# A change to a kernel

A Trainium2 kernel in raw Bass. Each change is traced through the code before it is run; then its result is given, and at the end why.

## The inputs

From the reference program:

~~~python
D_MODEL = 1024
BATCH = 1
SEQ = 512
DEPTH = 2
CONV_GROUPS = 8
CONV_GROUP_DIM = 64
CONV_DIM = CONV_GROUPS * CONV_GROUP_DIM
CONV_WIDTH = 3
GLA_HEADS = 4
GLA_DK = 64
GLA_DV = 128
GLA_RANK = 16
GLA_TAU = 16.0
GLA_CHUNK = 64
SWA_HEADS = 8
SWA_KV_HEADS = 2
SWA_HEAD_DIM = 64
SWA_WINDOW = 128
SWA_BLOCK = 128
ROPE_THETA = 500000.0
ROPE_DIM = SWA_HEAD_DIM // 4
N_BRANCHES = 3
BRANCH_WIDTH = 512
D_FF = 4 * D_MODEL
NORM_EPS = 1e-6
SPLITS = (CONV_DIM, CONV_DIM, CONV_DIM,
          GLA_HEADS * GLA_DK, GLA_HEADS * GLA_DK, GLA_HEADS * GLA_DV, GLA_HEADS * GLA_DV, GLA_RANK,
          SWA_HEADS * SWA_HEAD_DIM, SWA_KV_HEADS * SWA_HEAD_DIM, SWA_KV_HEADS * SWA_HEAD_DIM,
          N_BRANCHES * D_MODEL)
N_IN = sum(SPLITS)
kernel_name = "hybrid_conv_gla_swa_parallel_gated"
_drawn_inputs = setup_inputs
def setup_inputs(seed: int = 0) -> dict:
    key = jax.random.key(seed)
    ks = jax.random.split(key, 20)
    f32 = jnp.float32
    nrm = lambda k, shape, scale: jax.random.normal(k, shape, f32) * scale
    x = jax.random.normal(ks[0], (BATCH, SEQ, D_MODEL), f32)
    positions = jnp.broadcast_to(jnp.arange(SEQ, dtype=jnp.int32)[None, :], (BATCH, SEQ))
    return {
        "x": x,
        "positions": positions,
        "norm1_w": 1.0 + nrm(ks[1], (DEPTH, D_MODEL), 0.02),
        "w_in": nrm(ks[2], (DEPTH, D_MODEL, N_IN), D_MODEL ** -0.5),
        "conv_w": nrm(ks[3], (DEPTH, CONV_WIDTH, CONV_DIM), CONV_WIDTH ** -0.5),
        "conv_b": nrm(ks[4], (DEPTH, CONV_DIM), 0.02),
        "gla_wa2": nrm(ks[5], (DEPTH, GLA_RANK, GLA_HEADS * GLA_DK), GLA_RANK ** -0.5),
        "gla_ba": nrm(ks[6], (DEPTH, GLA_HEADS * GLA_DK), 0.1),
        "gla_onorm_w": 1.0 + nrm(ks[7], (DEPTH, GLA_DV), 0.02),
        "q_norm_w": 1.0 + nrm(ks[8], (DEPTH, SWA_HEAD_DIM), 0.02),
        "k_norm_w": 1.0 + nrm(ks[9], (DEPTH, SWA_HEAD_DIM), 0.02),
        "sinks": nrm(ks[10], (DEPTH, SWA_HEADS), 0.5),
        "w_branch": nrm(ks[11], (DEPTH, N_BRANCHES, BRANCH_WIDTH, D_MODEL), BRANCH_WIDTH ** -0.5),
        "w_o": nrm(ks[12], (DEPTH, D_MODEL, D_MODEL), D_MODEL ** -0.5),
        "norm2_w": 1.0 + nrm(ks[13], (DEPTH, D_MODEL), 0.02),
        "w_up": nrm(ks[14], (DEPTH, D_MODEL, D_FF), D_MODEL ** -0.5),
        "w_down": nrm(ks[15], (DEPTH, D_FF, D_MODEL), D_FF ** -0.5),
    }
def setup_inputs(seed=0):
    import zlib
    import numpy as np
    out = dict(_drawn_inputs(seed))
    spreads = {}
    factors = {'conv_b': 4.375,
     'gla_ba': 2.973,
     'gla_onorm_w': 6.801,
     'q_norm_w': 8.0,
     'k_norm_w': 8.0,
     'sinks': 56.848}
    for name, (base, spread) in spreads.items():
        noise = np.random.default_rng([zlib.crc32(name.encode()), seed]).standard_normal(out[name].shape)
        drawn = base * np.exp(spread * noise) if base else spread * noise
        out[name] = __import__('jax').numpy.asarray(drawn.astype(out[name].dtype))
    for name, factor in factors.items():
        out[name] = (out[name] * factor).astype(out[name].dtype)
    return out
~~~

## The kernel

This version passes the check below. Parts that the changes do not touch are left out, as marked.

~~~python
import concourse.bass as bass
from concourse import mybir
from contextlib import ExitStack
import numpy as np
D_MODEL, SEQ, DEPTH = 1024, 512, 2
P = 128
KT = D_MODEL // P
TT = SEQ // P
CONV_DIM, GLA_HEADS, GLA_DK, GLA_DV, GLA_RANK, GLA_CHUNK = 512, 4, 64, 128, 16, 64
SWA_HEADS, SWA_KV, SWA_DIM = 8, 2, 64
N_BRANCH, BRANCH_W, D_FF = 3, 512, 4096
BK = BRANCH_W // P
# ... lines 13 to 54 left out
PE_ORDER = """gq0.0 gq1.0 UT0 UT1 gk0.0 UT2 UT3 gk1.0 gq0.1 gq1.1 NROW gk0.1 gk1.1 kva0 kva1 kva2 kva3 sq0.012 AT sq0.3 sq1.0 ZA
sq1.123 sq2 sq3 gv0 gv1.01 KT0 gv1.23 gv2 gv3.012 KT1 ATT0 gv3.3 KD QT0 gr0.0 ATT1 QT1 gr0.1 QT2 gr0.2 SC0 QT3 gr0.3
gr1.01 SC1 KV0 gr1.23 PT0 gr2.01 KV1 PV0 gr2.23 gr3.0 PT1 SC2 gr3.12 SC3 gr3.3 GO0 cx0.0 GO1 PV1 cx0.1 cx1.0 PT2 cx1.1
# ... lines 58 to 73 stand in the diff
up22 up23 dn28 dn29 dn30 dn31 dn32 dn33 dn34 dn35 dn36 dn37 dn38 dn39 dn40 dn41 up24 up25 up26 up27 up28 up29 up30
up31 dn42 dn43 dn44 dn45 dn46 dn47 dn48 dn49 dn50 dn51 dn52 dn53 UT4 UT5 UT6 UT7 dn54 dn55""".split()
ACT_LATE = """+wo3 +wo4 +wo5 wc0 +wo6 wc1 wc2 +wo7 wc3 +wo8 wc4 wh1 +wo9 wh2 wc5 +wo10 wh3 +wo11 +wo12 +wo13 +up0 V0 V1 V2 V3 +up1
sq0 V4 +up2 +up3 sq2 sq1 V5 V6 sq3 V7 rl0 hh0 +up4 rl1 rl2 rl3 +up5 hh1 +up6 +up7 hh2 hh3 rl4 dh0 rl5 +dn0 hh4 +dn1
# ... lines 78 to 98 left out
for _u in PROJ + GATES + [u for u in MLP if u.startswith("up")]:
    _kind, _i = step_of(_u)
# ... lines 101 to 107 left out
ACC_BANKS = {}
for _u in LAYER:
    _kind, _i = step_of(_u)
    if _kind in TOKEN_KINDS:
# ... lines 112 to 122 left out
    elif _kind in ("gq", "gk"):
# ... lines 124 to 136 left out
FILL = {}
def add_fills(layer, words):
    for word in words:
        FILL[layer, word] = len(FILL)
for _l in range(DEPTH):
    for _word in PE_ORDER:
        _name = pieces_of(_word)[0]
        _kind, _i = step_of(_name)
        if _name in UNIT or (_kind == "UT" and _l == 0):
# ... lines 146 to 153 stand in the diff
    if _l < DEPTH - 1:
        add_fills(_l + 1, [f"UT{k}" for k in range(KT // 2, KT)])
X_TILES = [(0, 1), (2, 1), (1, 1), (3, 1), (0, 0), (1, 0), (2, 0), (3, 0)]
X_RIGHT = TT
PC = dict(cw=0, cb=12, ba=16, on=18, qn=19, kn=19 + SWA_DIM, sink=19 + 2 * SWA_DIM)
# ... lines 159 to 165 stand in the diff
PI_1, PI_2 = 6.28125, 0.001934051513671875
PI_3 = TWO_PI - PI_1 - PI_2
ROUND = 1.5 * 2.0 ** 23
def hybrid_trunk(nc, x, x_cols, positions, params, w_in, gla_wa2, w_branch, w_o, w_up, w_down, norms, consts, gmask, out):
    f32, f32r, i32 = mybir.dt.float32, mybir.dt.float32r, mybir.dt.int32
    ALU, ACT, AX = mybir.AluOpType, mybir.ActivationFunctionType, mybir.AxisListType
    ctx = ExitStack()
    with ctx:
        TILE = 2048
        BASE = -(-nc.sbuf_base // 64) * 64
        def at(name, tile, shape, dt=f32, extra=0):
            return nc.alloc_sbuf_tensor_at(name, [P] + shape, dt, offset=BASE + tile * TILE + extra)
# ... lines 178 to 205 left out
              (at("mixed_s1_lo", 72, [BK, SEQ], f32r)[:, :, 2 * P:], at("mixed_s1_hi", 56, [BK, SEQ], f32r)[:, :, 2 * P:])]
        m11, m12, m21, m22 = (mixed[:, BK * half:BK * half + BK, 2 * P * row:2 * P * row + 2 * P] for row in range(2) for half in range(2))
        mixed_diff = at("mixed_diff", 92, [BK, 2 * P])[:]
# ... lines 209 to 215 stand in the diff
        vd = at("swa_v", 90, [TT, SWA_KV, SWA_DIM])
        pT = at("probs_keys", 91, [2, 4, P])
        th = [at(f"gla_gate_tanh{i}", (93, 98)[i], [SEQ]) for i in range(2)]
# ... lines 219 to 239 left out
        def after(name, shape, dt=f32):
            nonlocal o
            t = nc.alloc_sbuf_tensor_at(name, [P] + shape, dt, offset=BASE + o)
            o += -(-4 * int(np.prod(shape)) // 64) * 64
# ... lines 244 to 249 stand in the diff
        raw_ga = after("raw_ga", [KT, GLA_RANK])
        small = after("small", [64])
        nw = after("norm_weights", [2 * DEPTH * KT])
        stat = after("stat", [3, TT * HEADS_Q])
        stat_i = after("stat_bits", [TT * HEADS_Q], i32)
# ... lines 255 to 265 left out
        sso = after("squares_o_sums", [TT, GLA_HEADS])
        fo = after("factors_o", [TT, GLA_HEADS])
        xss = after("squares_x_sums", [TT])
        rsq2 = after("rsqrt_tokens_mlp_sq", [TT])
        rsq2_minus = after("rsqrt_tokens_mlp_sq_minus", [TT])
# ... lines 271 to 277 stand in the diff
        bank = [ctx.enter_context(nc.psum_tensor(f"bank{i}", [P, SEQ], f32)) for i in range(4)]
        def sem(name):
            return ctx.enter_context(nc.semaphore(name))
        in_full, masks_full, pos_full, gm_full, nw_full, par_full, out_full = map(
            sem, "in_full masks_full pos_full gm_full nw_full par_full out_full".split())
        x_full = [sem(f"x_full{i}") for i in range(TT)]
        x_right = [sem(f"x_right{i}") for i in range(TT)]
        xc_full = [sem(f"x_columns_full{i}") for i in range(KT)]
        raw_full = [sem(f"raw_full{i}") for i in range(2)]
        raw_free = [sem(f"raw_free{i}") for i in range(2)]
        down_full = [sem(f"down_full{i}") for i in range(PAIRS)]
        down_free = [sem(f"down_free{i}") for i in range(PAIRS)]
        sum_3_full = [sem(f"sum_3_full{i}") for i in range(PAIRS)]
        sum_1_full = [sem(f"sum_1_full{i}") for i in range(PAIRS)]
        again_full = [sem(f"again_full{i}") for i in range(PAIRS)]
        sum_2_full = [sem(f"sum_2_full{i}") for i in range(PAIRS)]
        sum_4_full = [sem(f"sum_4_full{i}") for i in range(PAIRS)]
        acc_free = [sem(f"acc_free{i}") for i in range(4)]
        bank_free = [sem(f"bank_free{i}") for i in range(4)]
        (par_free, hi_done, lo_done, unit_done, tile_done, bank_full, ready0, rs_ready, a_ready, ga_ready,
# ... lines 298 to 313 stand in the diff
        def ahead(l, u):
            n = unit_at(l, u) + AHEAD
            return (n // UNITS, LAYER[n % UNITS]) if n < DEPTH * UNITS else None
# ... lines 317 to 357 left out
        def tile_ready(engine, l, key, t):
            banks = ACC_BANKS[key]
            if t < len(banks) - 1:
                engine.wait_ge(tile_done, l * TILES + TILE_OF[key] + t + 1)
            elif len(banks) == TT:
                engine.wait_ge(unit_done, unit_at(l, key + "3") + 1 + UNIT_CREDIT)
            else:
                kind = {"w": "wo", "p": "dn"}[key[0]]
                engine.wait_ge(unit_done, unit_at(l, f"{kind}{2 * int(key[1:]) + 1}") + 1 + UNIT_CREDIT)
# ... lines 367 to 371 left out
        def _(sp):
            sp.dma_start(cst[:, 0:CC["scan"]], consts[:, 0:CC["scan"]]).then_inc(in_full, 16)
# ... lines 374 to 392 left out
            sp.dma_start(raw[0][:, KT // 2:, :], rows(w_in, 0, KT // 2 * P, KT // 2, COL["gq"], SLAB_COLS)).then_inc(first_full, 16)
# ... lines 394 to 398 left out
            for l in range(DEPTH):
# ... lines 400 to 421 left out
                for g in range(N_BRANCH):
                    for half in range(2):
                        if g == 1:
                            blocks_in(0, half, w_o[l])
                        first = 8 * g + 4 * half
# ... lines 427 to 451 left out
        def _(pe):
            pe.sem_inc(unit_done, UNIT_CREDIT)
            pe.wait_ge(ready0, 1)
            def open_bank(l, name):
                f = FILL[l, name]
                pe.wait_ge(bank_free[f % 4], f // 4 + 1)
                return bank[f % 4]
# ... lines 459 to 485 left out
            def token_unit(l, u, left_h, left_l, tiles=range(TT), ready=None, ready_at=None):
# ... lines 487 to 493 left out
                for t in tiles:
# ... lines 495 to 497 left out
                    for row in range(2):
                        k = 2 * part + row
                        to = acc[t][:, 0:cols]
# ... lines 501 to 507 left out
            def product(l, u, tiles):
                kind, number = step_of(u)
                pair, i = number % 2, use_of(l, u)[1]
                key = f"{'w' if kind == 'wo' else 'p'}{number // 2}"
                n = l * QUARTERS + number // 14
                h, lo = wh_rows[unit_at(l, u) % SPLIT], wl_rows[unit_at(l, u) % SPLIT]
                if tiles[0] == 0:
# ... lines 515 to 519 left out
                    else:
                        ready, first = ((hid_ready, 8 * n), (hid_ready, 8 * n + 4), (sums_ready, 4 * n), (sums_ready, 4 * n),
                                        (diff_ready, 4 * n), (sums_ready, 4 * n), (hid_ready, 8 * n + 4))[i]
                        pe.wait_ge(ready, first + 2 * pair + 2)
                for t in tiles:
                    if pair == 0:
                        open_acc(l, key, t)
                    to = acc[ACC_BANKS[key][t]]
# ... lines 528 to 563 left out
            for l in range(DEPTH):
                for step in PE_ORDER if l else PE_FIRST + PE_ORDER[PE_ORDER.index("kva0"):]:
# ... lines 566 to 586 left out
                    elif kind == "ZA":
                        for pair in range(2):
                            b = open_bank(l, word + "ab"[pair])
                            pe.wait_ge(ga_ready, l + 1)
                            nc.tensor.matmul(b[:], wa2[:, pair * P:(pair + 1) * P], gaT[0:GLA_RANK, :],
                                             start=True, stop=True).then_inc(bank_full, 1)
                    elif kind in ("KD", "QT"):
# ... lines 594 to 599 left out
                        last.then_inc(bank_full, 1)
                    elif kind == "KT":
# ... lines 602 to 605 left out
                        last.then_inc(bank_full, 1)
                    elif kind == "ATT":
                        both = [open_bank(l, word + half) for half in "ab"]
                        pe.wait_ge(gla_qk, l * 2 + i + 1)
                        for t in range(TT):
                            for odd, c in ((0, 0), (1, 1), (0, 1), (1, 0)):
# ... lines 612 to 615 left out
                                if t == TT - 1 and odd != c:
                                    last.then_inc(bank_full, 1)
                    elif kind == "KV":
# ... lines 619 to 621 left out
                        for t in (3, 0, 1, 2):
                            for odd, h in ((0, 0), (1, 1), (0, 1), (1, 0)):
# ... lines 624 to 630 left out
                                if t == 2 and odd != h:
                                    last.then_inc(bank_full, 1)
                    elif kind == "GO":
# ... lines 634 to 643 left out
                        for c in range(4 * i, 4 * i + 4):
                            to = slice(GLA_CHUNK * (c % 2), GLA_CHUNK * (c % 2 + 1))
                            for pair in range(2 if c else 0):
                                at_o = slice((c // 2 % 2 * 2 + pair) * P, (c // 2 % 2 * 2 + pair + 1) * P)
                                for odd in range(2):
# ... lines 649 to 653 left out
                                    if c % 4 == 3 and pair == 1:
                                        last.then_inc(bank_full, 1)
                    elif kind == "YT":
# ... lines 657 to 660 left out
                        last.then_inc(bank_full, 1)
                    elif kind == "SC":
# ... lines 663 to 665 left out
                        first = 0 if n else P
                        for j in range(2):
                            for odd in range(2):
                                r = SWA_DIM * odd
                                last = nc.tensor.matmul(
                                    both[odd][:, j * 2 * P + first:(j + 1) * 2 * P],
                                    sq[r:r + SWA_DIM, 2 * half + j, n * P:(n + 1) * P],
                                    kd[r:r + SWA_DIM, (n - 1) * P + first:(n + 1) * P], start=True, stop=True)
                                if j == 1:
# ... lines 675 to 685 stand in the diff
                        def weighted(kv, cur):
                            r = SWA_DIM * kv
# ... lines 688 to 698 stand in the diff
                def gates(g, first):
                    for half in range(2):
                        for kind, i in gate_steps(g, half):
                            if kind == "gate":
                                if i >= first:
# ... lines 704 to 714 left out
                for step in PE_LATE:
                    word, pieces = pieces_of(step)
                    kind, i = step_of(word)
                    if kind == "V":
                        if i < KT // 2:
                            pe.wait_ge(x_left_added, 32 * (l + 1))
# ... lines 721 to 725 left out
                    elif l < DEPTH - 1:
                        transposed_x(l + 1, word, x_upd, 16 * l + 8 + X_RIGHT)
        @block.scalar
        def _(act):
            act.dma_start(nw[:], norms).then_inc(nw_full, 16)
# ... lines 731 to 737 stand in the diff
                return bank[f % 4], bank_free[f % 4]
            def split_high(l, u):
                if step_of(u)[0] in BLOCK_KINDS:
# ... lines 741 to 752 left out
                nc.scalar.activation(split_view(True, u, l), raw_view(u), ACT.Copy).then_inc(hi_done, 1)
# ... lines 754 to 756 left out
            def norm_high(l, name, second):
# ... lines 758 to 764 left out
                nc.scalar.activation(uh[:, k, :], b[:], ACT.Copy, scale=nw[:, col:col + 1]).then_inc(u_hi, 1)
# ... lines 766 to 769 left out
            def sum_high(l, i):
                act.wait_ge(ws_val, l * 4 + (4 if i else 1))
                nc.scalar.activation(ws[i][1], ws_sum[i], ACT.Copy, scale=0.5).then_inc(ws_hi, 1)
            act.wait_ge(ready0, 1)
            nc.scalar.activation(junk[:, 0:1], zero_col, ACT.Sin)
            act.wait_ge(angle_ready, 1)
            nc.scalar.activation(sin8[:], angle[:, 0], ACT.Sin)
            nc.scalar.activation(angle[:, 2], angle[:, 0], ACT.Sin, scale=0.5).then_inc(sines_ready, 1)
            def first_high(u, k):
                return nc.scalar.activation(split_view(True, u)[:, k], raw_view(u)[:, k], ACT.Copy)
            act.wait_ge(first_full, 16)
            first_high("gq0", slice(KT // 2, KT)).then_inc(first_hi, 1)
# ... lines 782 to 784 left out
            first_high("gq1", slice(KT // 2, KT)).then_inc(first_hi, 1)
            for k in range(KT // 2):
                if k == KT // 2 - 1:
                    act.wait_ge(raw_full[0], 16)
                    first_high("gq0", slice(0, KT // 2)).then_inc(hi_done, 1)
                norm_high(0, f"UT{k}", 0)
            first_high("gq1", slice(0, KT // 2)).then_inc(hi_done, 1)
            split_high(0, "gk0")
            for l in range(DEPTH):
                for word in ACT_ORDER:
# ... lines 795 to 800 left out
                    elif kind == "ss":
                        if l:
                            act.wait_ge(x_upd, 16 * (l - 1) + 8 + max(X_TILES.index((i, half)) for half in range(2)) + 1)
# ... lines 804 to 823 left out
                    elif kind == "gv":
                        a, free = tile_ready(act, l, "gv", i)
                        nc.scalar.activation(vt[:, i, :], a[:], ACT.Copy, scale=rst[:, i:i + 1]).then_inc(free, 1)
# ... lines 827 to 832 left out
                    elif kind == "gate":
                        act.wait_ge(gate_scaled, l * 24 + i + 1)
                        nc.scalar.activation(gt[:, i, :], gt[:, i, :], ACT.Tanh, scale=0.5).then_inc(gate_ready, 1)
                    elif kind == "cb":
                        act.wait_ge(conv_val, l * 4 + i + 1)
                        nc.scalar.activation(yh[:, i, :], conv[i % 2][:], ACT.Copy).then_inc(conv_hi, 1)
# ... lines 839 to 851 left out
                    elif kind == "ZB":
# ... lines 853 to 856 left out
                        nc.scalar.activation(gb[:], b_end[:], ACT.Exp, scale=-1.0 / 16).then_inc(gla_exps, 1)
                    elif kind == "KT":
                        b, free = filled(l, word)
                        nc.scalar.activation(kendT[:, i].rearrange("p t n -> p (t n)"), b[:], ACT.Copy).then_inc(free, 1)
                        nc.scalar.drain().then_inc(kendT_ready, 1)
                    elif kind in ("KD", "QT"):
                        b, free = filled(l, word)
                        nc.scalar.activation(kd[:] if kind == "KD" else sq[:, i, :], b[:], ACT.Copy).then_inc(free, 1)
                        nc.scalar.drain().then_inc(qT_ready, 1)
                    elif kind == "GO":
                        if i:
                            act.wait_ge(yo_summed, l * 4 + 2)
                        for odd in range(2):
                            b, free = filled(l, word + "ab"[odd])
                            o4 = b[:].rearrange("p (t k n) -> p t k n", t=2, k=2)
                            nc.scalar.activation(yo[i][:, :, odd::2, :], o4, ACT.Copy)
                            nc.scalar.activation(sqo[odd][:], o4, ACT.Square).then_inc(free, 1)
                            nc.scalar.drain().then_inc(yo_sq, 1)
                    elif kind == "YT":
                        b, _ = filled(l, word)
# ... lines 877 to 900 stand in the diff
                        for odd in range(2):
                            r = slice(SWA_DIM * odd, SWA_DIM * (odd + 1))
                            last = nc.scalar.activation(
                                yh[r, 8 + 2 * half:10 + 2 * half, n * P:(n + 1) * P],
                                b[r, 2 * odd * P:(2 * odd + 2) * P].rearrange("p (j c) -> p j c", j=2), ACT.Copy)
                        last.then_inc(pv_hi, 1)
                for g in range(N_BRANCH):
                    for half in range(2):
                        for kind, i in gate_steps(g, half):
                            if kind == "gate" and i >= 4:
                                split_ahead(l, f"gate{i}")
                                act.wait_ge(gate_scaled, l * 24 + i + 1)
                                nc.scalar.activation(gt[:, i % 4, :], gt[:, i % 4, :], ACT.Tanh, scale=0.5).then_inc(gate_ready, 1)
                            elif kind == "br":
# ... lines 915 to 918 left out
                                if g == N_BRANCH - 1:
                                    act.wait_ge(mixed_done, l * 8 + i % 8 + 1)
                                    nc.scalar.activation(yh[:, i % 8, :], mixed[:, i % 8, :], ACT.Copy, scale=0.5).then_inc(mx_hi, 1)
                for word in ACT_LATE:
# ... lines 923 to 935 left out
                    elif kind == "sq":
                        act.wait_ge(x_upd, 16 * l + (6, 8, 6, 8)[i])
                        if i < 2:
                            act.wait_ge(x_left_added, 32 * (l + 1))
# ... lines 940 to 942 left out
                    elif kind == "wc":
# ... lines 944 to 946 left out
                        nc.scalar.activation(g, a[:], ACT.Copy).then_inc(free, 1)
                        nc.scalar.drain().then_inc(wg_ready, 1)
# ... lines 949 to 953 left out
                    elif kind == "hh":
                        if k < BK:
                            nc.scalar.activation(h11[0][:, k, :], hid[:, k, 0:2 * P], ACT.Copy).then_inc(hid_hi, 1)
                        else:
                            nc.scalar.activation(h2[0][:, k - BK, :], hid[:, k, :], ACT.Copy).then_inc(hid_hi, 1)
                    elif kind == "dh":
                        act.wait_ge(diff_val, l * QUARTERS + i + 1)
                        nc.scalar.activation(hd[0][:], hd_sum[:], ACT.Copy).then_inc(diff_hi, 1)
                    elif kind == "sh":
                        act.wait_ge(sums_val, l * QUARTERS * BK + i + 1)
                        nc.scalar.activation(hs[0][:, i % BK], hs_sum[:, i % BK], ACT.Copy).then_inc(sums_hi, 1)
        @block.gpsimd
        def _(pool):
            for l in range(DEPTH):
                for use in range(USES):
# ... lines 969 to 978 left out
                    for pair in range(PAIRS):
                        b11, b12, b21, b22 = blocks(pair)
                        pool.wait_ge(down_full[pair], (n + 1) * 32)
                        pool.dma_start(b12, b22, accum_op=ALU.add).then_inc(sum_3_full[pair], 16)
# ... lines 983 to 1020 left out
        def _(dve):
# ... lines 1022 to 1028 left out
            def filled(l, name):
                f = FILL[l, name]
                dve.wait_ge(bank_full, f + 1)
                return bank[f % 4], bank_free[f % 4]
# ... lines 1033 to 1121 left out
            for l in range(DEPTH):
                for word in DVE_ORDER:
# ... lines 1124 to 1207 left out
                    elif kind == "ZA":
                        for pair in range(2):
                            b, free = filled(l, word + "ab"[pair])
                            V.tensor_scalar(gb[:, pair, :], b[:], par[:, PC["ba"] + pair:PC["ba"] + pair + 1], None,
                                            ALU.add).then_inc(free, 1)
# ... lines 1213 to 1252 left out
                        V.tensor_tensor(kin[:, i, :], gk[:, i, :], kin[:, i, :], ALU.mult)
                        V.drain()
                        V.tensor_tensor(gk[:, i, :], gk[:, i, :], gb[:, i, :], ALU.mult).then_inc(gla_qk, 1)
                    elif kind == "ATT":
                        for odd in range(2):
                            b, free = filled(l, word + "ab"[odd])
                            V.copy_predicated(attm[:, 2 * i + odd], gm[:].unsqueeze(1).broadcast_to([P, TT, P]),
                                              b[:].rearrange("p (t n) -> p t n", t=TT)).then_inc(free, 1)
                            V.drain().then_inc(att_ready, 1)
                    elif kind == "KV":
                        be, free_e = filled(l, word + "a")
                        bo, free_o = filled(l, word + "b")
                        V.tensor_copy(S[:, i, 0, :], be[:, 0:P])
# ... lines 1266 to 1274 left out
                    elif kind == "GO":
                        for odd in range(2):
                            dve.wait_ge(yo_sq, l * 4 + 2 * i + odd + 1)
                            V.tensor_reduce(sso[:, 2 * i:2 * i + 2, odd::2], sqo[odd][:], AX.X, ALU.add).then_inc(yo_summed, 1)
# ... lines 1279 to 1292 left out
                    elif kind == "YT":
                        b, free = filled(l, word)
                        dve.wait_ge(gla_hi, l * 4 + i + 1)
                        V.scalar_tensor_tensor(out=yl[:, 4 + i, :], in0=b[:], scalar=par[:, PC["on"]:PC["on"] + 1],
# ... lines 1297 to 1312 stand in the diff
                        V.drain()
                        V.tensor_scalar(neg4[buf], m4, -1.0, None, ALU.mult)
                        V.tensor_tensor(d4[buf], sink, m4, ALU.subtract)
                        V.drain().then_inc(scores_ready, 1)
                    elif kind == "SM":
                        dve.wait_ge(exps_ready, l * 8 + i + 1)
                        V.tensor_tensor(den4[i % 2], sum4[i % 2], es4[i % 2], ALU.add)
# ... lines 1320 to 1325 stand in the diff
                        dve.wait_ge(pv_hi, l * 8 + i + 1)
                        for odd in range(2):
                            r = slice(SWA_DIM * odd, SWA_DIM * (odd + 1))
                            at_y = (r, slice(8 + 2 * half, 10 + 2 * half), slice(n * P, (n + 1) * P))
                            last = V.tensor_tensor(yl[at_y], b[r, 2 * odd * P:(2 * odd + 2) * P].rearrange("p (j c) -> p j c", j=2),
# ... lines 1331 to 1336 left out
                def mixed_low(d):
                    dve.wait_ge(mx_hi, l * 8 + d + 1)
                    V.scalar_tensor_tensor(out=yl[:, d, :], in0=mixed[:, d, :], scalar=0.5, in1=yh[:, d, :].bitcast(f32),
                                           op0=ALU.mult, op1=ALU.subtract).then_inc(mx_ready, 1)
                def sum_low(i):
                    dve.wait_ge(ws_hi, l * 4 + i + 1)
                    V.scalar_tensor_tensor(out=ws[i][0], in0=ws_sum[i], scalar=0.5, in1=ws[i][1].bitcast(f32),
                                           op0=ALU.mult, op1=ALU.subtract).then_inc(ws_ready, 1)
                for g in range(N_BRANCH):
                    final = g == N_BRANCH - 1
                    for half in range(2):
                        first = 8 * g + 4 * half
                        for kind, i in gate_steps(g, half):
# ... lines 1350 to 1360 left out
                            dve.wait_ge(gate_ready, l * 24 + i + 1)
                            a, free = done(dve, l, f"br{i}")
                            V.scalar_tensor_tensor(out=T[i % 2], in0=gt[:, i % 4, :], scalar=1.0, in1=a[:],
                                                   op0=ALU.add, op1=ALU.mult).then_inc(free, 1)
                            V.drain()
                            V.tensor_tensor(mixed[:, i % 8, :], mixed[:, i % 8, :], T[i % 2], ALU.add)
                            if final:
                                V.drain().then_inc(mixed_done, 1)
                                if i % 8 == BK - 1:
                                    V.tensor_tensor(mixed_diff, m21, m11, ALU.subtract).then_inc(ws_val, 1)
# ... lines 1371 to 1377 left out
                def down_sums(q, place, t):
                    i, last = PRODUCT[place], q == QUARTERS - 1
                    a, free = tile_ready(dve, l, f"p{PRODUCTS * q + place}", t)
                    if i in (1, 5, 6):
                        row, half = {1: (0, 0), 5: (0, 1), 6: (1, 0)}[i]
                        scaled_into_x(row, t, half, a[:]).then_inc(free, 1)
                        if last and i != 5:
                            V.drain().then_inc(x_upd, 1)
                        return
                    if last and i == 3:
                        scaled_into_x(0, t, 1, a[:])
                        scaled_into_x(1, t, 1, a[:]).then_inc(free, 1)
                        V.drain().then_inc(x_upd, 2)
# ... lines 1391 to 1394 left out
                    else:
                        V.tensor_tensor(g, g, a[:], ALU.add).then_inc(free, 1)
# ... lines 1397 to 1428 left out
                def branch_fold(i):
                    g1, g6, _, g7 = (g[:] for g in gsum)
                    if i == 1:
                        dve.wait_ge(wg_ready, l * 6 + 4)
                        V.tensor_tensor(g7, g7, g6, ALU.add).then_inc(g_full, 1)
# ... lines 1434 to 1436 left out
                for word in DVE_LATE:
# ... lines 1438 to 1447 left out
                    elif kind == "ws":
# ... lines 1449 to 1453 left out
                        V.drain().then_inc(ws_val, 3)
# ... lines 1455 to 1485 left out
                    elif kind == "dl":
                        dve.wait_ge(diff_hi, l * QUARTERS + i + 1)
                        V.tensor_tensor(hd[1][:], hd_sum[:], hd[0][:].bitcast(f32), ALU.subtract).then_inc(diff_ready, 4)
# ... lines 1489 to 1506 left out
def constants():
    c = np.zeros((P, N_CONST), np.float32)
    p = np.arange(P)
    c[p, CC["ident"] + p] = 1.0
# ... lines 1511 to 1522 stand in the diff
    a = {k: np.asarray(v) for k, v in inputs.items()}
    def cols(w):
# ... lines 1525 to 1533 left out
        np.broadcast_to(sinks, (DEPTH, P, SWA_HEADS))], axis=2)
    norms = np.concatenate([a["norm1_w"], a["norm2_w"]]).reshape(2 * DEPTH * KT, P).T
    consts, gmask = constants()
# ... lines 1537 to 1549 left out
~~~

## The check

Each version is built for the chip and then run in the instruction-level simulator with its race detector on. The run must end, and the outputs must be finite and agree with the reference within bounds. A version can fail by a data race, a semaphore race, a deadlock, NaN or inf, wrong values, a read of memory that it has not written, or a refusal by the build. The simulator fills memory that was never written with NaN and refuses most reads of bytes that still belong to an earlier tile. The race detector takes semaphore waits and drains, with what follows from them, as order. Queue order serves between TensorE's matmuls and transposes, except in the row-tile case below; on another engine it does not order a compute instruction's write after an earlier compute instruction's read, whatever the distance. It also counts as data races, when nothing orders them, two engines on one PSUM bank and 32-partition quadrant, reads included; two matmuls from different row tiles of one tiling mode into one bank and quadrant; and two Pool instructions in which different Q7 cores both read or both write the same 16 partitions, the cores being counted from each operand's start partition. A wait on an engine's compute instruction covers its earlier compute instructions. Most reads of SBUF or PSUM bytes last written under another tensor's name are refused, padding included.

## Change 1, to the kernel above

~~~diff
--- before.py
+++ after.py
@@ -58,16 +58,16 @@
 cx2.0 PV2 cx2.1 cx3 cc0.0 PT3 SC4 cc0.1 PV3 SC5 YT0 cc1 cc2 cc3.0 YT1 PT4 cc3.1 SC6 YT2 PV4 cb0 PT5 YT3 cb1.0 SC7 PV5
 cb1.1 cb2 PT6 cb3 PV6 gate0.0 PT7 gate0.1 gate1.0 PV7 gate1.1 gate2 gate3""".split()
 PE_FIRST = "gq0.0 gq1.0 gq0.1 gq1.1 gk0 gk1.0 UT0 NROW gk1.1".split()
-ACT_ORDER = """+gk1 UT0 UT1 ss0 UT2 UT3 ss1 ss2 ss3 +kva0 +kva1 attz +kva2 +kva3 +sq0 +sq1 +sq2 kva0 kva1 kva2 kva3 +sq3 +gv0 ZA +gv1
-+gv2 sq0 sq1 sq2 sq3 ZB +gv3 KT0 +gr0 +gr1 +gr2 gv0 gv1 KT1 gv2 KD +gr3 gv3 QT0 QT1 QT2 QT3 +cx0 SC0 SM0 SC1 +cx1 PT0
-SM1 PV0 +cx2 gr0 PT1 gr1 gr2 SC2 gr3 +cx3 GO0 SC3 SM2 GO1 +cc0 SM3 PV1 PT2 mz1 +cc1 mz2 mz0 mz3 PV2 +cc2 +cc3 PT3 SC4
-+cb0 YT0 PV3 SM4 +cb1 SC5 +cb2 SM5 YT1 PT4 +cb3 YT2 PV4 SC6 +gate0 PT5 YT3 SM6 cb0 PV5 +gate1 SC7 +gate2 PT6 SM7 cb1
-cb2 +gate3 PV6 PT7 +br0 cb3 gate0 PV7 +br1 gate1 +br2 gate2 gate3""".split()
+ACT_ORDER = """+gk1 UT0 UT1 ss0 UT2 UT3 ss1 ss2 ss3 +kva0 +kva1 attz +kva2 +kva3 +sq0 +sq1 +sq2 kva0 kva1 kva2 kva3 ptz +sq3 +gv0 ZA +gv1
++gv2 sq0 sq1 sq2 sq3 ZB +gv3 KT0 +gr0 +gr1 +gr2 gv0 gv1 KT1 gv2 KD +gr3 gv3 QT0 QT1 QT2 QT3 +cx0 SC0 SM0 SC1 +cx1
+SM1 PV0 +cx2 gr0 gr1 gr2 SC2 gr3 +cx3 GO0 SC3 SM2 GO1 +cc0 SM3 PV1 mz1 +cc1 mz2 mz0 mz3 PV2 +cc2 +cc3 SC4
++cb0 YT0 PV3 SM4 +cb1 SC5 +cb2 SM5 YT1 +cb3 YT2 PV4 SC6 +gate0 YT3 SM6 cb0 PV5 +gate1 SC7 +gate2 SM7 cb1
+cb2 +gate3 PV6 +br0 cb3 gate0 PV7 +br1 gate1 +br2 gate2 gate3""".split()
 DVE_ORDER = """+gk1 UT0 UT1 UT2 UT3 RN +kva0 NROW gk0 +kva1 +kva2 gk1 +kva3 +sq0 +sq1 +sq2 kva0 kva1 kva2 kva3 +sq3 AT +gv0 ZA ZB
-+gv1 sq0 sq1 sq2 sq3 +gv2 X0 +gv3 QS +gr0 QM +gr1 X1 QR +gr2 ATT0 +gr3 ATT1 SC0 +cx0 SM0 SC1 KV0 SM1 +cx1 KV1 PV0 +cx2
-gr0 SC2 gr1 gr2 SC3 gr3 +cx3 SM2 GO0 SM3 cx0 GO1 OS YG0 cx1 YG1 +cc0 +cc1 cx2 +cc2 PV1 PV2 cx3 +cc3 SC4 cc0 ct0 SM4
-SC5 +cb0 YT0 +cb1 cc1 PV3 SM5 cc2 +cb2 YT1 cc3 SC6 +cb3 YT2 PV4 SM6 cv0 +gate0 YT3 ct1 SC7 cl0 ct2 SM7 PV5 cv1 cv2
-+gate1 +gate2 cl1 ct3 +gate3 PV6 cv3 cl2 +br0 cl3 gate0 PV7 gate1 +br1 gate2 +br2 gate3""".split()
++gv1 sq0 sq1 sq2 sq3 +gv2 X0 +gv3 QS +gr0 QM +gr1 X1 QR +gr2 ATT0 +gr3 ATT1 SC0 +cx0 SM0 SC1 KV0 SM1 +cx1 PT0 KV1 PV0 +cx2
+gr0 PT1 SC2 gr1 gr2 SC3 gr3 +cx3 SM2 GO0 SM3 cx0 GO1 OS YG0 PT2 cx1 YG1 +cc0 +cc1 cx2 +cc2 PV1 PV2 cx3 +cc3 PT3 SC4 cc0 ct0 SM4
+SC5 +cb0 YT0 +cb1 cc1 PV3 SM5 cc2 +cb2 YT1 PT4 cc3 SC6 +cb3 YT2 PV4 SM6 cv0 PT5 +gate0 YT3 ct1 SC7 cl0 ct2 SM7 PV5 cv1 cv2
++gate1 +gate2 PT6 cl1 ct3 +gate3 PV6 cv3 cl2 +br0 PT7 cl3 gate0 PV7 gate1 +br1 gate2 +br2 gate3""".split()
 PE_LATE = """wo0 wo1 wo2 wo3 wo4 wo5 wo6 wo7 wo8 wo9 wo10 wo11 wo12 V0 V1 V2 V3 wo13 up0.0 V4 V5 V6 V7 up1.0 up2.0 up3.0 up0.1
 up1.1 up2.1 up3.1 up4 up5 up6 up7 dn0 dn1 dn2 dn3 dn4 dn5 dn6 dn7 dn8 dn9 dn10 dn11 dn12 dn13 up8 up9 up10 up11 up12
 up13 up14 up15 dn14 dn15 dn16 dn17 dn18 dn19 dn20 dn21 dn22 dn23 dn24 dn25 dn26 dn27 up16 up17 up18 up19 up20 up21
@@ -146,8 +146,6 @@
             continue
         if _kind in ("KV", "SC", "ZA", "ATT", "GO"):
             add_fills(_l, [f"{_word}a", f"{_word}b"])
-        elif _kind == "PT":
-            add_fills(_l, [f"{_word}cur"] if _i % TT == 0 else [f"{_word}prev", f"{_word}cur"])
         else:
             add_fills(_l, [_word])
     add_fills(_l, [f"V{k}" for k in range(KT)])
@@ -159,7 +157,7 @@
 N_PARAMS = 19 + 2 * SWA_DIM + SWA_HEADS
 ROPE_HALF = SWA_DIM // 4 // 2
 CC = dict(ident=0, invf=128, ones=136, scan=137, swam=649)
-N_CONST = 905
+N_CONST = 777
 HEADS_Q = SWA_HEADS + SWA_KV
 PARAM_DMAS = 3
 TWO_PI = 6.283185307179586
@@ -209,7 +207,7 @@
         ws_sum = (mixed_diff, m11, m12, m21)
         vt = at("gla_v_tokens", 72, [TT, SEQ])
         attm = at("gla_att", 76, [GLA_HEADS, TT, P])
-        sm = [at(f"probs{i}", 80 + 2 * i, [4, 2 * P]) for i in range(2)]
+        sm = [at(f"probs{i}", 80 + 2 * i, [4, P]) for i in range(2)]
         gt = at("gate_tanh", 80, [4, SEQ])
         sq = at("swa_q", 84, [4, SEQ])
         kd = at("swa_k", 88, [SEQ])
@@ -244,6 +242,7 @@
             return t
         cst = after("consts", [N_CONST])
         gm = after("gla_mask", [P], i32)
+        keys_of = after("block_masks", [2, P], i32)
         par = after("params", [N_PARAMS])
         wa2 = nc.alloc_sbuf_tensor_at("wa2", [GLA_RANK, 256], f32, offset=BASE + o)
         o += 1024
@@ -271,7 +270,8 @@
         ident, ones = cst[:, 0:P], cst[:, CC["ones"]:CC["ones"] + 1]
         invf = cst[:, CC["invf"]:CC["invf"] + ROPE_HALF]
         scanm = cst[:, CC["scan"]:CC["scan"] + SEQ]
-        swam = cst[:, CC["swam"]:CC["swam"] + 2 * P]
+        swam = cst[:, CC["swam"]:CC["swam"] + P]
+        in_block_before = swam.bitcast(i32)
         neg4, d4, sum4, es4, den4 = ([small[:, 8 * i + 4 * j:8 * i + 4 * j + 4] for j in range(2)] for i in range(5))
         m4, one_col, zero_col = small[:, 40:44], small[:, 45:46], small[:, 46:47]
         acc = [ctx.enter_context(nc.psum_tensor(f"acc{i}", [P, SEQ], f32)) for i in range(4)]
@@ -298,16 +298,16 @@
          z_biased, softplus_ready, b_ready, gla_exps, gla_qk, kva_read, sq_sq, sq_summed, v_ready, gr_tanh, rg_ready,
          kendT_ready, att_ready, states_ready, yo_sq, yo_summed, ytok_ready, gla_hi, ygla_ready, q_roped, qT_ready,
          conv_val, conv_hi, yconv_ready, pv_hi, yswa_ready, scores_ready, exps_ready, den_ready,
-         probs_ready, pprev_ready, pcur_ready, gate_scaled, gate_ready, mixed_done, mx_hi, mx_ready, x_upd,
+         probs_ready, probs_T_ready, gate_scaled, gate_ready, mixed_done, mx_hi, mx_ready, x_upd,
          x_summed, u_hi, u_ready, hid_val, hid_hi, hid_ready, sums_val, sums_hi, sums_ready, diff_val, diff_hi,
-         diff_ready, ws_val, ws_hi, ws_ready, wg_ready, g_full, x_left_added, x_right_added, angle_ready, sines_ready, first_full, first_hi, first_lo) = map(sem, """
+         diff_ready, ws_val, ws_hi, ws_ready, wg_ready, g_full, x_left_added, x_right_added, angle_ready, sines_ready, first_full, first_hi, first_lo, probs_T_zero) = map(sem, """
          par_free hi_done lo_done unit_done tile_done bank_full ready0 rs_ready a_ready ga_ready
          z_biased softplus_ready b_ready gla_exps gla_qk kva_read sq_sq sq_summed v_ready gr_tanh rg_ready
          kendT_ready att_ready states_ready yo_sq yo_summed ytok_ready gla_hi ygla_ready q_roped qT_ready
          conv_val conv_hi yconv_ready pv_hi yswa_ready scores_ready exps_ready den_ready
-         probs_ready pprev_ready pcur_ready gate_scaled gate_ready mixed_done mx_hi mx_ready x_upd
+         probs_ready probs_T_ready gate_scaled gate_ready mixed_done mx_hi mx_ready x_upd
          x_summed u_hi u_ready hid_val hid_hi hid_ready sums_val sums_hi sums_ready diff_val diff_hi
-         diff_ready ws_val ws_hi ws_ready wg_ready g_full x_left_added x_right_added angle_ready sines_ready first_full first_hi first_lo""".split())
+         diff_ready ws_val ws_hi ws_ready wg_ready g_full x_left_added x_right_added angle_ready sines_ready first_full first_hi first_lo probs_T_zero""".split())
         UNIT_CREDIT = SPLIT
         def unit_at(l, u):
             return l * UNITS + UNIT[u]
@@ -675,11 +675,10 @@
                                     last.then_inc(bank_full, 1)
                     elif kind == "PT":
                         pe.wait_ge(probs_ready, l * 8 + i + 1)
-                        for cur in ((0, 1) if i % TT else (1,)):
-                            b = open_bank(l, word + ("cur" if cur else "prev"))
-                            for h in range(4):
-                                last = nc.tensor.transpose(b[:, h * P:(h + 1) * P], sm[i % 2][:, h, cur * P:(cur + 1) * P], ident)
-                            last.then_inc(bank_full, 1)
+                        b = open_bank(l, word)
+                        for h in range(4):
+                            last = nc.tensor.transpose(b[:, h * P:(h + 1) * P], sm[i % 2][:, h, :], ident)
+                        last.then_inc(bank_full, 1)
                     elif kind == "PV":
                         half, n = i // TT, i % TT
                         b = open_bank(l, word)
@@ -688,11 +687,10 @@
                             return nc.tensor.matmul(b[r:r + SWA_DIM, 2 * kv * P:(2 * kv + 2) * P], vd[:, n - 1 + cur, kv, :],
                                                     pT[:, cur, 2 * kv:2 * kv + 2, :].rearrange("p h c -> p (h c)"),
                                                     start=cur == 0 or n == 0, stop=cur == 1)
+                        pe.wait_ge(probs_T_ready, l * 8 + i + 1)
                         if n:
-                            pe.wait_ge(pprev_ready, l * 6 + half * 3 + n)
                             for kv in range(SWA_KV):
                                 weighted(kv, 0)
-                        pe.wait_ge(pcur_ready, l * 8 + i + 1)
                         for kv in range(SWA_KV):
                             last = weighted(kv, 1)
                         last.then_inc(bank_full, 1)
@@ -731,7 +729,8 @@
             act.dma_start(pos_i[:], positions).then_inc(pos_full, 16)
             for k in range(KT // 2, KT // 2 + 2):
                 act.dma_start(xc[:, k, :], x_cols[k * P:(k + 1) * P]).then_inc(xc_full[k], 16)
-            act.dma_start(gm[:], gmask).then_inc(gm_full, 16)
+            act.dma_start(gm[:], gmask[:, 0:P]).then_inc(gm_full, 16)
+            act.dma_start(keys_of[:], gmask[:, P:].rearrange("p (c n) -> p c n", c=2)).then_inc(gm_full, 16)
             def filled(l, name):
                 f = FILL[l, name]
                 act.wait_ge(bank_full, f + 1)
@@ -877,24 +876,20 @@
                         nc.scalar.activation(yh[:, 4 + i, :], b[:], ACT.Copy, scale=par[:, PC["on"]:PC["on"] + 1]).then_inc(gla_hi, 1)
                     elif kind == "SC":
                         act.wait_ge(scores_ready, l * 8 + i + 1)
-                        keys = slice(0, 2 * P) if i % TT else slice(P, 2 * P)
                         buf = i % 2
                         for h in range(4):
-                            nc.scalar.activation(sm[buf][:, h, keys], sm[buf][:, h, keys], ACT.Exp,
+                            nc.scalar.activation(sm[buf][:, h, :], sm[buf][:, h, :], ACT.Exp,
                                                  bias=neg4[buf][:, h:h + 1], accum_out=sum4[buf][:, h:h + 1])
                         nc.scalar.activation(es4[buf], d4[buf], ACT.Exp).then_inc(exps_ready, 1)
                     elif kind == "SM":
                         act.wait_ge(den_ready, l * 8 + i + 1)
-                        keys = slice(0, 2 * P) if i % TT else slice(P, 2 * P)
                         for h in range(4):
-                            last = nc.scalar.activation(sm[i % 2][:, h, keys], sm[i % 2][:, h, keys], ACT.Copy,
+                            last = nc.scalar.activation(sm[i % 2][:, h, :], sm[i % 2][:, h, :], ACT.Copy,
                                                         scale=den4[i % 2][:, h:h + 1])
                         last.then_inc(probs_ready, 1)
-                    elif kind == "PT":
-                        for cur in ((0, 1) if i % TT else (1,)):
-                            b, free = filled(l, word + ("cur" if cur else "prev"))
-                            nc.scalar.activation(pT[:, cur].rearrange("p h c -> p (h c)"), b[:], ACT.Copy).then_inc(free, 1)
-                            nc.scalar.drain().then_inc(pcur_ready if cur else pprev_ready, 1)
+                    elif kind == "ptz":
+                        nc.scalar.activation(pT[:].rearrange("p c h n -> p (c h) n"),
+                                             zero_col.unsqueeze(2).broadcast_to([P, 2 * 4, P]), ACT.Copy).then_inc(probs_T_zero, 1)
                     elif kind == "PV":
                         b, _ = filled(l, word)
                         half, n = i // TT, i % TT
@@ -1297,16 +1292,22 @@
                                                in1=yh[:, 4 + i, :].bitcast(f32), op0=ALU.mult, op1=ALU.subtract).then_inc(free, 1)
                         V.drain().then_inc(ygla_ready, 1)
                     elif kind == "SC":
-                        first, buf = 0 if i % TT else P, i % 2
+                        buf = i % 2
                         if i >= 2:
-                            dve.wait_ge(bank_full, FILL[l, f"PT{i - 2}cur"] + 1)
+                            dve.wait_ge(bank_full, FILL[l, f"PT{i - 2}"] + 1)
                         for odd in range(2):
                             b, free = filled(l, word + "ab"[odd])
-                            V.tensor_tensor(sm[buf][:, 2 * odd:2 * odd + 2, first:],
-                                            b[:].rearrange("p (j c) -> p j c", j=2)[:, :, first:],
-                                            swam.unsqueeze(1).broadcast_to([P, 2, 2 * P])[:, :, first:], ALU.add).then_inc(free, 1)
-                        V.drain()
-                        V.tensor_reduce(m4, sm[buf][:, :, first:], AX.X, ALU.max)
+                            to, keys = sm[buf][:, 2 * odd:2 * odd + 2, :], b[:].rearrange("p (j c) -> p j c", j=2)
+                            if i % TT:
+                                V.tensor_copy(to, keys[:, :, P:])
+                                V.drain()
+                                V.copy_predicated(to, in_block_before.unsqueeze(1).broadcast_to([P, 2, P]),
+                                                  keys[:, :, 0:P]).then_inc(free, 1)
+                            else:
+                                V.tensor_tensor(to, keys[:, :, P:], swam.unsqueeze(1).broadcast_to([P, 2, P]),
+                                                ALU.add).then_inc(free, 1)
+                        V.drain()
+                        V.tensor_reduce(m4, sm[buf][:], AX.X, ALU.max)
                         V.drain()
                         sink = par[:, PC["sink"] + i // TT * 4:PC["sink"] + i // TT * 4 + 4]
                         V.tensor_tensor(m4, m4, sink, ALU.max)
@@ -1320,6 +1321,14 @@
                         V.drain()
                         V.reciprocal(den4[i % 2], den4[i % 2])
                         V.drain().then_inc(den_ready, 1)
+                    elif kind == "PT":
+                        b, free = filled(l, word)
+                        dve.wait_ge(probs_T_zero, l + 1)
+                        for cur in ((0, 1) if i % TT else (1,)):
+                            last = V.copy_predicated(pT[:, cur], keys_of[:, cur].unsqueeze(1).broadcast_to([P, 4, P]),
+                                                     b[:].rearrange("p (h n) -> p h n", h=4))
+                        last.then_inc(free, 1)
+                        V.drain().then_inc(probs_T_ready, 1)
                     elif kind == "PV":
                         b, free = filled(l, word)
                         half, n = i // TT, i % TT
@@ -1511,12 +1520,11 @@
     c[:, CC["ones"]] = 1.0
     half = ROPE_HALF
     c[:, CC["scan"]:CC["scan"] + SEQ] = np.arange(SEQ) % GLA_CHUNK != 0
-    key = np.arange(2 * P)[None, :]
-    c[:, CC["swam"]:CC["swam"] + 2 * P] = np.where((key > p[:, None]) & (key <= p[:, None] + P), 0.0, -3.0e38)
+    c[:, CC["swam"]:CC["swam"] + P] = np.where(p[None, :] <= p[:, None], 0.0, -3.0e38)
     freq = np.float32(500000.0) ** (-np.arange(0, 2 * half, 2, dtype=np.float32) / np.float32(2 * half))
     c[:, CC["invf"]:CC["invf"] + half] = freq[None, :]
     g = (p[None, :] >= p[:, None]) & (p[None, :] // GLA_CHUNK == p[:, None] // GLA_CHUNK)
-    return c, g.astype(np.int32)
+    return c, np.concatenate([g, p[None, :] < p[:, None], p[None, :] >= p[:, None]], axis=1).astype(np.int32)
 def kernel(**inputs):
     import concourse.bacc as _bacc
     from concourse.bass_utils import run_bass_kernel_spmd as _run
~~~

### Trace

1. The diff in order.
- Order lists: ACT_ORDER drops PT0 to PT7 and gains `ptz` after `kva3`. DVE_ORDER gains PT0 to PT7.
- FILL: each PT takes one bank fill instead of up to two.
- Constants: `N_CONST` 905 to 777; `swam` is [P,128]; `gmask` is [P,384].
- SBUF: `sm[i]` shrinks to [4,P] (2048 bytes); new `keys_of` [2,P] i32.
- Semaphores: `pprev_ready` and `pcur_ready` go; `probs_T_ready` and `probs_T_zero` come.
- PE: PT does four transposes into one bank; PV waits once.
- ACT: two DMAs raise `gm_full`; SC and SM use all 128 columns; `ptz` zeroes `pT`.
- DVE: SC merges two key blocks into one; PT scatters into `pT` by mask.

2. Does the merged mathematics hold? The old mask kept key > p and key <= p+128 over 256 columns. For each column c in 0..127 this allows the previous key when c > p and the current key when c <= p: exactly one. SC copies `keys[:, :, P:]`, drains, then overwrites with `keys[:, :, 0:P]` where `in_block_before` is nonzero. The word of 0.0 is 0 and that of -3.0e38 is nonzero, so the predicate is c > p. For i = 0 and 4 there is no previous block, and the add of `swam` pushes c > p to a probability of zero. Maximum, sum and scaling see the same allowed keys as before.

3. Does the transposed side agree? Rows of the transpose are keys and columns are queries. `keys_of[:, 0]` is query < key (previous) and `keys_of[:, 1]` is query >= key (current), complements as required. Elements outside the masks must be zero. `ptz` writes all 2*4*128 words, and each later PT overwrites the same masked positions. PT4 leaves old values in half 0, but PV4 has n = 0 and skips `weighted(kv, 0)`; PT5 rewrites that half's masked positions before PV5. The values close.

4. Are the operands legal? `copy_predicated` takes an SBUF i32 mask, one PSUM tensor and an SBUF output, the shape ATT uses, and all start at partition 0. The Trainium skill, in its PSUM page, allows a VectorE instruction one tensor input from PSUM, and there is one here. `ptz` reads `zero_col`, [P,1], broadcast to [P,8,P] and writes SBUF from ScalarE. Memory after `cst` changes by -512 + 1024 = +512 bytes; the total cannot be formed because allocations are left out, and the growth is small.

5. Can bank order deadlock? PE runs SC1, KV0, PT0, KV1, PV0. DVE runs SC1, KV0, SM1, PT0, KV1, PV0. PE's PT0 needs `probs_ready` 1 from ACT SM0, which needs DVE SM0; both come earlier. ACT then does SC1, `+cx1`, SM1, PV0, and needs nothing from DVE's PT0 until PV0. The fills KV1a, KV1b, PV0, PT1, SC2a, SC2b put SC2a and SC2b on the banks of KV1a and KV1b, which DVE frees after PT0. SC3a and SC3b reuse PV0's and PT1's banks, and DVE's PT1 precedes its SC2. For gr0, ACT needs acc tile 0 through gr3.0, which PE issues before PT1, so DVE's `gr0 PT1` does not wait in a circle. At the end PE has PV6, gate0.0, PT7, gate0.1 and DVE has PV6, PT7, gate0. No cycle appears.

6. Is `pT` overwritten while PV reads it? DVE PT1 waits for PT1's fill. PE issues PV0 before PT1, and the fill's wait covers earlier PE instructions. The pairs PV1/PT2, PV2/PT3, PV3/PT4, PV4/PT5, PV5/PT6 and PV6/PT7 stand in the same order in PE_ORDER. The drain before `probs_T_ready` orders the writes before PV. On the other buffer, SC2 waits for `FILL[l, "PT0"] + 1`, so PE has read `sm[0]` before DVE overwrites it. Both close.

7. Is `ptz` early enough and late enough? `pT` starts at tile 91 and spans 4096 bytes, so its second half shares tile 92 with `mixed_diff`. In layer 1 `ptz` follows ACT's kva3, which depends on layer-1 projections and hence on the finished layer 0. DVE's PT waits for `probs_T_zero` at l + 1, with one increment a layer, so it sees zeros written under `pT`'s name. Other tenants of tiles 91 and 92 are in lines left out. The removed ACT PT waits also stood before items such as `mz1`; those bodies are left out too.

8. Who orders the masks? Formerly one DMA raised `gm_full` by 16. Now:
`act.dma_start(gm[:], gmask[:, 0:P]).then_inc(gm_full, 16)`
`act.dma_start(keys_of[:], ...).then_inc(gm_full, 16)`
The semaphore ends at 32. No hunk changes a wait on `gm_full`; its wait is in a line left out and therefore the same in both versions. Could that line already ask for 32? In the old kernel the one printed increment gives 16, outside the layer loop, so a wait for 32 would have hung a kernel that passes, unless an unseen DMA also raised it. Then the new total would be 48 and a wait for the old total would still be partial. So the wait is met below the new total.

9. Does issue on the same ACT queue make the first 16 mean `gm`? The Trainium skill, in its DMA page, says that SDMA engines finish independently and that two DMAs in flight on one semaphore can pass a wait for 16 with increments of the other. So 16 may be a mixture, or may come from the `keys_of` DMA alone. This is a wait that different increments can meet. Elsewhere the kernel waits for a full total on a shared count, as in `pool.wait_ge(down_full[pair], (n + 1) * 32)`; here the total is not waited for.

10. Does some later wait rescue `keys_of`? PT's printed waits are `bank_full` and `probs_T_zero`. PE's transposes do not depend on this DMA, and `ptz` is an ACT compute instruction after the DMA was issued, which is not its completion. The read of `keys_of` is thus also unordered, a data race, but it comes at PT0. Before it, ATT0 reads `gm`, behind the ambiguous wait.

11. Weighing. The arithmetic, the bank cycle and the reuse of `pT` and `sm` hold. The certain fault is the partial wait on a semaphore that two concurrent DMAs now raise. It is met at the `gm_full` wait, before ATT0, while the missing order on `keys_of` is met later, at PT0. The forecast is a semaphore race, with a data race on `gm` or `keys_of` as the next likely report.

Verdict before the run: it fails with a semaphore race (chance of passing: 6 in 100).

### Result

The version failed with a semaphore race.

~~~text
SemaphoreRace: DVE (I-12717) waits for semaphore $103 gm_full >= 16, which can be met by Activation (I-9310) (incremented it to 16) and also by Activation (I-9311) (incremented it to 32): on hardware the wait may pass after either.
~~~

## Trying a fix

Steps 8 to 10 found this fault: I-9310 and I-9311 match the `gm` and `keys_of` loads, both raising $103 `gm_full`, so DVE's I-12717 can meet `gm_full >= 16` from either. The repair must make each load's completion distinct and give PT its own wait for `keys_of`.

~~~diff
--- before.py
+++ after.py
@@ -281,4 +281,5 @@
         in_full, masks_full, pos_full, gm_full, nw_full, par_full, out_full = map(
             sem, "in_full masks_full pos_full gm_full nw_full par_full out_full".split())
+        keys_full = sem("keys_full")
         x_full = [sem(f"x_full{i}") for i in range(TT)]
         x_right = [sem(f"x_right{i}") for i in range(TT)]
@@ -731,5 +732,5 @@
                 act.dma_start(xc[:, k, :], x_cols[k * P:(k + 1) * P]).then_inc(xc_full[k], 16)
             act.dma_start(gm[:], gmask[:, 0:P]).then_inc(gm_full, 16)
-            act.dma_start(keys_of[:], gmask[:, P:].rearrange("p (c n) -> p c n", c=2)).then_inc(gm_full, 16)
+            act.dma_start(keys_of[:], gmask[:, P:].rearrange("p (c n) -> p c n", c=2)).then_inc(keys_full, 16)
             def filled(l, name):
                 f = FILL[l, name]
@@ -1324,4 +1325,5 @@
                     elif kind == "PT":
                         b, free = filled(l, word)
+                        dve.wait_ge(keys_full, 16)
                         dve.wait_ge(probs_T_zero, l + 1)
                         for cur in ((0, 1) if i % TT else (1,)):
~~~

`gm_full` again has one printed increment of 16, and `keys_full` reaches 16 only when its load has landed. DVE's PT waits for that before reading `keys_of`. One semaphore is added to a total that is partly hidden. The DMA depends on no PT, so the wait adds no cycle. The main risk is a fault hidden so far: the early `ptz` write may meet another tenant of tiles 91 and 92. Chance of passing: 79 in 100.

The patched version passed the check.

The run confirms separate counts for the two loads; the patched version was not run on a chip. The patch cures the fault and keeps the whole change, for one more semaphore. Its PT wait binds only at the first PT. "The repair must make each load's completion distinct and give PT its own wait" is too strong: one wait on DVE for the shared total of 32, before ATT0 and in place of the wait for 16, would also order both reads.

## Why change 1 failed

When two DMAs in flight each raise one semaphore by 16, a count of 16 does not show that either has landed. The Trainium skill's page on DMA says so of the chip: the engines finish independently, and the increments of one DMA can fill the count that a wait meant for the other. Before the change, one printed DMA raised the semaphore, so the wait asked for its full total.

On a chip, `gm` or `keys_of` could be read before landing. That hazard is real by the DMA page, though the loads are issued early and the frequency of harm was not run.

The trace in hindsight. One clause goes too far: step 9 says that 16 "may come from the `keys_of` DMA alone". By the DMA page, 128-partition loads use all 16 engines and each increment lands only after that engine's earlier writes, so with both loads on the ACT queue the first 16 can be a mixture but not `keys_of` alone. The mixture is enough for the fault. Step 9 decided it, with step 8's argument that the left-out wait stayed below the new total; the message rules out step 8's alternative of a further DMA raising the count to 48. The place of the wait, "before ATT0", rested on left-out lines, and the message names DVE but not the word it serves. Step 10's second fault, `keys_of` read at PT0 with no wait of its own, is closed in the patched version by `dve.wait_ge(keys_full, 16)`. The patched version keeps the merged masks, bank order and `ptz`, so in the simulator the doubts in steps 2, 3, 5, 6 and 7 are settled.

To carry over. When a change adds a second DMA to a semaphore that an existing wait already uses, compare the wait's value with the new total. While both can be in flight, a wait for the first 16 identifies neither transfer. The wait stays good if the second DMA's increment is ordered after the wait, or after the increments that the wait counts.
